# A change to a kernel

A Trainium2 kernel in raw Bass. Each change is traced through the code before it is run; then its result is given, and at the end why.

## The inputs

From the reference program:

~~~python
D_MODEL = 1024
BATCH = 1
SEQ = 256
DEPTH = 2
DEC_BATCH = 8
DEC_SEQ = 1
PAST_LEN = 2048
PAGE_SIZE = 128
N_EVEN = (DEPTH + 1) // 2
N_ODD = DEPTH // 2
MIX_A = D_MODEL // 2
MIX_B = D_MODEL - MIX_A
HG_HEAD_DIM = 128
HG_HEADS = MIX_A // HG_HEAD_DIM
GDN_HEAD_DIM = 128
GDN_HEADS = MIX_B // GDN_HEAD_DIM
GDN_CONV = 4
POOL_WINDOWS = (2, 4, 8, 16)
POOL_GROUPS = len(POOL_WINDOWS)
POOL_GROUP_DIM = D_MODEL // POOL_GROUPS
POOL_BUF = max(POOL_WINDOWS) - 1
D_FF = ((8 * D_MODEL // 3 + 127) // 128) * 128
IN_EVEN = 4 * MIX_A + 4 * MIX_B + 2 * GDN_HEADS
HG_CHUNK = 32
GDN_CHUNK = 64
EPS = 1e-6
kernel_name = 'hybrid_hgrn2_gdn_pool_decoder_step'
~~~

The reference program's inputs, by name, type and shape:

~~~text
x_prompt: float32 [1, 256, 1024]
x_sample: float32 [8, 1, 1024]
state_hgrn: float32 [1, 8, 4, 128, 128]
state_gdn: float32 [1, 8, 4, 128, 128]
state_gdn_conv: float32 [1, 8, 3, 1536]
state_pool: float32 [1, 8, 15, 1024]
hgrn_lb: float32 [1, 512]
w_in_even: float32 [1, 1024, 4104]
hgrn_norm_w: float32 [1, 128]
gdn_conv_w: float32 [1, 4, 1536]
gdn_a_log: float32 [1, 4]
gdn_dt_bias: float32 [1, 4]
gdn_norm_w: float32 [1, 128]
w_out_even: float32 [1, 1024, 1024]
pool_w_in: float32 [1, 1024, 1024]
pool_w_group: float32 [1, 4, 256, 256]
pool_scale: float32 [1, 1024]
norm_ffn1: float32 [2, 1024]
ffn1_w_gate: float32 [2, 1024, 2816]
ffn1_w_up: float32 [2, 1024, 2816]
ffn1_w_down: float32 [2, 2816, 1024]
norm_mix: float32 [2, 1024]
norm_ffn2: float32 [2, 1024]
ffn2_w_gate: float32 [2, 1024, 2816]
ffn2_w_up: float32 [2, 1024, 2816]
ffn2_w_down: float32 [2, 2816, 1024]
final_norm: float32 [1024]
~~~

## The kernel

This version passes the check below. Parts that the changes do not touch are left out, as marked.

~~~python
from contextlib import ExitStack
import numpy as np
import concourse.bass as bass
from concourse import mybir
F32 = mybir.dt.float32
F32R = mybir.dt.float32r
BF16 = mybir.dt.bfloat16
U16 = mybir.dt.uint16
ALU = mybir.AluOpType
ACT = mybir.ActivationFunctionType
P = 128
EPS = 1e-6
PROMPT, NSAMP = 256, 8
TOK = PROMPT + NSAMP
CH = PROMPT // P
D, DFF = 1024, 2816
KD, KF = D // P, DFF // P
BLK = 256
NB = DFF // BLK
HEADS, DH = 4, 128
MIX = D // 2
CONV = 4
CT = 3 * MIX // P
WINDOWS = (2, 4, 8, 16)
PBUF = max(WINDOWS) - 1
PAD = PBUF + 1
LEVELS = 7
SLOT = 1024
WARM, HOLD = 13, 8
RAW, SPL = 4, 4
LEAD = SPL - 1
READ = {1: 4, 2: 5, 4: 6, 5: 7}
GROUPS = (3, 2, 1, 0)
ORDER5 = (6, 7, 4, 5, 2, 3, 0, 1)
SUMB = (7, 5, 7, 7, 0, 2, 0)
POOLED = (8, 7, 8, 8, 7, 8, 7)
FFN_SLOTS = NB * 4 + KF
PROJ = [10, 11, 8, 9, 12, 13, 2, 3, 0, 1, 4, 5, 6, 7, 14, 15]
WO = [(0, 0), (1, 0), (0, 1), (1, 1), (2, 0), (2, 1), (3, 0), (3, 1)]
S_FFN = [0, FFN_SLOTS + 40, 2 * FFN_SLOTS + 40, 3 * FFN_SLOTS + 48]
S_PROJ = FFN_SLOTS
S_WOUT = S_PROJ + 32
S_PIN = 3 * FFN_SLOTS + 40
TOTAL = 4 * FFN_SLOTS + 48
assert S_PIN + 8 == S_FFN[3] and S_FFN[3] + FFN_SLOTS == TOTAL
C_NORM, C_SCALE, C_CONV, C_HGN, C_GDN, NPAR = 0, 56, 64, 112, 113, 114
def build(nc, A, O_):
# ... lines 48 to 51 left out
    FFN_W = [(f1g[0], f1u[0], f1d[0]), (f2g[0], f2u[0], f2d[0]),
             (f1g[1], f1u[1], f1d[1]), (f2g[1], f2u[1], f2d[1])]
    FFN_NORM = [0, 2, 3, 5]
    ctx = ExitStack()
    with ctx:
        def sb(name, shape, dt=F32, on=None):
            return (on or ctx).enter_context(nc.sbuf_tensor(name, shape, dt))
        def sem(name):
            return ctx.enter_context(nc.semaphore(name))
# ... lines 61 to 65 left out
        rstd = sb("rstd", [P, TOK])
        ident = sb("ident", [P, P])
        mean_w = sb("mean_w", [P, P])
        ones = sb("ones", [P, P])
# ... lines 70 to 74 left out
        WAB = sb("WAB", [P, KD, 8])
        SEL = sb("SEL", [P, 4, NSAMP])
# ... lines 77 to 84 left out
        XH = sb("XH", [P, KD * TOK])
        XL = sb("XL", [P, KD * TOK])
        HS1, HS2, TOTS = XL[:, 0:512], XL[:, 512:1024], XL[:, 1024:2048]
        PT = sb("PT", [P, 32, TOK])
        C = sb("C", [P, CT, TOK])
        O = sb("O", [P, KD, TOK])
        DEC = sb("DEC", [P, 8, P])
        AT = sb("AT", [P, 8, P])
# ... lines 93 to 95 left out
        TU = sb("TU", [P, 16, P])
        T = TU[:, 0:8, :]
        U = TU[:, 8:16, :]
        CROW = TU[:, :, :].rearrange("p i n -> p (i n)")[:, 0:CT * P]
        XVK = sb("XVK", [P, 24, P])
        X = XVK[:, 0:8, :]
        VT = XVK[:, 8:16, :]
        KT = XVK[:, 16:24, :]
        VN = sb("VN", [P, 8, P])
        KTf = KT.rearrange("p i n -> p (i n)")
        QK4 = KTf[:, 128:256].rearrange("p (h bh bl m) -> p h bh bl m", h=4, bh=2, bl=4)
        READS = KTf[:, 256:768]
        QE = sb("QE", [P, 4, P])
        S1 = sb("S1", [P, 4, P])
        S2 = sb("S2", [P, 4, P])
        PTf = PT[:, :, :].rearrange("p a b -> p (a b)")
        QP, KS = PTf[:, 16 * TOK:16 * TOK + 1024], PTf[:, 16 * TOK + 1024:16 * TOK + 2048]
        ATT = PTf[:, 16 * TOK + 2048:16 * TOK + 3072].rearrange("p (i n) -> p i n", n=P)
        HVT = PTf[:, 0:1024].rearrange("p (i n) -> p i n", n=P)
        HKT = PTf[:, 1024:2048].rearrange("p (i n) -> p i n", n=P)
        GG = sb("GG", [P, 4, TOK])
        SBUFS = sb("SBUFS", [P, 2, NSAMP, P])
        def SV(j):
            if j in (2, 3):
                return O[:, :, :].rearrange("p a t -> p (a t)")[:, (j - 2) * 1024:(j - 1) * 1024]\
                    .rearrange("p (b n) -> p b n", n=P)
            if j in (4, 5):
                return XH[:, (j - 4) * 1024:(j - 3) * 1024].rearrange("p (b n) -> p b n", n=P)
            return SBUFS[:, j % 2]
        RN = sb("RN", [P, TOK])
# ... lines 126 to 129 left out
        KVH = sb("KVH", [P, 2, 32], F32R)
        KV3 = sb("KV3", [P, 2, 3, 32])
        KM = sb("KM", [96, HEADS, P], F32R)
        VM = sb("VM", [96, NSAMP, P], F32R)
        fold = sb("fold", [96, 32])
        headm = sb("headm", [96, HEADS])
        diagm = sb("diagm", [96, NSAMP])
        WV = sb("WV", [P, 5, 32])
        CB = sb("CB", [P, CT, 24])
        SMALL = sb("SMALL", [P, 384])
        cnt = sb("cnt", [P, 4, 16])
        rinv = sb("rinv", [P, 3])
        GB = XVK[0:8, :, :].rearrange("p i n -> p (i n)")[:, 0:8 * TOK].rearrange("p (a t) -> p a t", a=8)
        ROWS2 = O[:, :, :].rearrange("p a b -> p (a b)")
        PBUFR = SBUFS[:, :, :, :].rearrange("p a b n -> p (a b n)")
        ps = ctx.enter_context(nc.psum_tensor("ps", [P, 8, 512], F32))
# ... lines 146 to 162 left out
        def st(name):
            if name not in stage_sem:
                stage_sem[name] = sem(name)
            return stage_sem[name]
# ... lines 167 to 171 left out
        def group_w(half):
            return (DEC, AT)[half][:, :, :].rearrange("p a b -> p (a b)").rearrange("p (a n) -> p a n", n=256)
        def tile_of(n, z):
            return ORDER5[z] if n == 5 else z
        def parts(n):
            return (x_hi, x_lo) if n == 1 else (xw_hi, xw_lo)
        def sum_bank(n):
            return SUMB[n]
        def v(base, i, per):
            return base if i is None else base + i * per
        def samples_stored(eng, bufs=range(6)):
            for r in bufs:
                eng.wait_ge(st(f"samp_out{r}"), 32 if r < 2 else 16)
        def mixer_space_free(eng):
            eng.wait_ge(st("stored"), 16 * 3)
            eng.wait_ge(st("hs2_out"), 16)
            samples_stored(eng)
        def half_cols(flat, l, side):
            return flat.rearrange("p (j two r) -> p j two r", two=2, r=1 << l)[:, :, side, :]
        @block.sync
        def _(sp):
            def load(s, src, i=None):
                if s >= RAW:
                    sp.wait_ge(lo_done, v(s - RAW + 1, i, 8))
                sp.dma_start(raw[:, s % RAW, :], src).then_inc(raw_in[s % RAW], 16)
            def cols(w, half, c0):
                return w[half * 512:(half + 1) * 512, :].rearrange("(k p) n -> p k n", p=P)[:, :, bass.ds(c0, BLK)]
            def load4(s, src, i=None):
                if s >= RAW:
                    sp.wait_ge(lo_done, v(s - RAW + 1, i, 8))
                sp.dma_start(raw[:, s % RAW, :].rearrange("p (k n) -> p k n", k=4), src)\
                    .then_inc(raw_in[s % RAW], 16)
# ... lines 204 to 233 left out
            for c in range(3):
# ... lines 235 to 237 left out
                else:
                    sp.dma_start(y_sample[:, 0, :], PTf[0:NSAMP, c * D:(c + 1) * D]).then_inc(st("y_out"), 16)
            sp.wait_ge(st("y_out"), 16 * 3)
        def even_scalar(act, tick, link, norm, root):
            A = nc.scalar
            def slots(lo, hi):
                for q in range(lo, hi):
                    tick(S_PROJ + q)
            def tap0(c0):
                act.wait_ge(p_ready, c0 // 2 + 2 if c0 == 8 else (2 if c0 == 4 else 4))
                for c in range(c0, c0 + 4):
                    w = C_CONV + (CONV - 1) * CT + c
                    ins = A.activation(C[:, c, 0:PROMPT], PT[:, 16 + c, 0:PROMPT], ACT.Identity, scale=par[:, w:w + 1])
                ins.then_inc(st("tap0"), 1)
# ... lines 252 to 254 left out
            act.wait_ge(st("conv_hist_T"), 1)
            A.copy(CB[:, :, :], ps[:, 6, 0:CT * 24].rearrange("p (c r) -> p c r", c=CT)).then_inc(st("conv_hist"), 1)
            tap0(4)
            act.wait_ge(st("gate_rows"), 1)
# ... lines 259 to 273 left out
            act.wait_ge(st("tok_T"), 1)
            A.copy(SMALL[:, 0:32], ps[:, 6, 0:32]).then_inc(st("gb_tok"), 1)
            act.wait_ge(st("conv"), 2)
            A.activation(C[:, 8:12, :], C[:, 8:12, :], ACT.Silu).then_inc(st("conv_silu"), 1)
            act.wait_ge(st("gb_rows_mm"), 1)
            A.activation(SMALL[:, 96:128], ps[:, 7, 0:32], ACT.Exp)
            A.copy(SMALL[:, 128:160], ps[:, 7, 32:64]).then_inc(st("bs"), 1)
            act.wait_ge(st("cum_mm"), 2)
            A.activation(QE[:, :, :], psA[:, 4:8, :], ACT.Exp)
# ... lines 283 to 291 left out
            def decay_state(j):
                act.wait_ge(st(f"samp_in{j if j < 6 else j - 6}"), 16 if j < 6 else 32)
                h = j % 4
                for b in range(NSAMP):
                    col = SMALL[:, 96 + 8 * h + b:97 + 8 * h + b] if j < 4 else GG[:, h, PROMPT + b:PROMPT + b + 1]
                    ins = A.activation(SV(j)[:, b, :], SV(j)[:, b, :], ACT.Identity, scale=col)
                ins.then_inc(st("samp_dec"), 1)
            act.wait_ge(st("bs"), 1)
            for j in range(4):
# ... lines 301 to 313 left out
            act.wait_ge(st("tiles_T"), 1)
            A.copy(VT[:, :, :], psB).then_inc(st("tiles_copied"), 1)
            slots(27, 28)
            A.activation(qpv, qa[:, :, 0:PROMPT], ACT.Silu)
            A.activation(SMALL[:, 224:256].rearrange("p (h b) -> p h b", h=4), qa[:, :, PROMPT:TOK],
                         ACT.Silu).then_inc(st("hg_in"), 1)
            slots(28, 30)
            act.wait_ge(st("samp_read"), 1)
            A.copy(READS, ps[:, 6, :]).then_inc(st("read_rows"), 1)
            slots(30, 31)
            act.wait_ge(st("tiles_T"), 3)
            act.wait_ge(st("hg_in"), 1)
            A.copy(HVT, psD).then_inc(st("tiles_copied"), 1)
            act.wait_ge(st("samp_vn"), 1)
            A.copy(KVH[:, 0, :].rearrange("p (h b) -> p h b", h=4), C[:, 4:8, PROMPT:TOK])
            A.copy(KVH[:, 1, :], WV[:, 0, :]).then_inc(st("kv_hi"), 1)
            slots(31, 32)
            gates = [lambda: A.activation(PT[:, 12:16, :], PT[:, 12:16, :], ACT.Sigmoid),
                     lambda: A.activation(PT[:, 28:32, :], PT[:, 28:32, :], ACT.Silu).then_inc(st("gates"), 1)]
            for l in range(1, LEVELS):
                act.wait_ge(st("inv_x"), l)
                if l == 1:
                    act.wait_ge(st("inv"), 1)
                A.copy(half_cols(Xf, l, 0), half_cols(psAf, l, 0)).then_inc(st("inv_xc"), 1)
                if l == 3:
                    act.wait_ge(p_ready, 16)
                    gates[0]()
                if l == 1:
                    act.wait_ge(st("kv3"), 1)
                    A.copy(KVH[:, 0, :], SMALL[:, 192:224])
                    A.copy(KVH[:, 1, :].rearrange("p (h b) -> p h b", h=4), PT[:, 8:12, PROMPT:TOK])\
                        .then_inc(st("kv_hi"), 1)
                if l == LEVELS - 1:
                    gates[1]()
                    act.wait_ge(st("gates"), 1)
                    A.activation(PT[:, 12:16, :], PT[:, 12:16, :], ACT.Identity, scale=par[:, C_HGN:C_HGN + 1])
                    A.activation(PT[:, 28:32, :], PT[:, 28:32, :], ACT.Identity, scale=par[:, C_GDN:C_GDN + 1])\
                        .then_inc(st("gates"), 1)
                if l in READ:
                    decay_state(READ[l])
                if l < LEVELS - 1:
                    act.wait_ge(st("inv_u"), l)
                    A.copy(U[:, :, :], psC).then_inc(st("inv"), 1)
            act.wait_ge(st("tiles_T"), 5)
            A.copy(HKT, psC).then_inc(st("tiles_copied"), 1)
            act.wait_ge(st("hs_mm"), 1)
            A.copy(HS1, ps[:, 2, :]).then_inc(st("hs1"), 1)
            act.wait_ge(st("s1_mm"), 1)
            A.copy(S1[:, :, :], psA[:, 0:4, :]).then_inc(st("s1"), 1)
            act.wait_ge(st("ho_mm"), 1)
            samples_stored(act, (2, 3))
            A.copy(O[:, 0:4, 0:PROMPT], psC.rearrange("p (h c) t -> p h (c t)", h=4)).then_inc(st("o_copied"), 1)
            act.wait_ge(st("o_copied"), 1)
            act.wait_ge(st("so"), 2)
            act.wait_ge(st("norm_ss"), 1)
            A.activation(hn[:, 0:4, :], O[:, 0:4, :], ACT.Square).then_inc(st("norm_sq"), 1)
# ... lines 370 to 372 left out
            act.wait_ge(st("o_mm"), 1)
            A.copy(O[:, 4:8, 0:P], psA[:, 0:4, :])
            A.copy(O[:, 4:8, P:2 * P], psA[:, 4:8, :]).then_inc(st("o_copied"), 1)
            act.wait_ge(st("o_copied"), 2)
            A.activation(hn[:, 4:8, :], O[:, 4:8, :], ACT.Square).then_inc(st("norm_sq"), 1)
# ... lines 378 to 380 left out
            for k in range(KD):
                if k % 4 == 0:
                    act.wait_ge(st("o_norm"), 2 * (k // 4) + 2)
                A.copy(x_hi[:, k, :], O[:, k, :]).then_inc(st("o_hi"), 1)
            for q in range(8):
                tick(S_WOUT + q)
# ... lines 387 to 389 left out
        def odd_scalar(act, tick, norm, root):
            tick(S_PIN)
            root(4)
            for q in range(1, 4):
                tick(S_PIN + q)
            for q in range(4, 8):
                tick(S_PIN + q)
            act.wait_ge(st("prow_T"), 1)
            nc.scalar.copy(C[0:23, 0:4, 0:256], ps[0:23, 0:2, :].rearrange("p b (i n) -> p (b i) n", n=256))\
                .then_inc(st("prow"), 1)
            norm(5)
        @block.scalar
        def _(act):
            chain = [0]
            def link(ins):
                chain[0] += 1
                ins.then_inc(act_chain, 1)
                act.wait_ge(act_chain, chain[0])
            def tick(s, i=None):
                w = s + LEAD
                if w >= TOTAL:
                    return
                if w >= SPL:
                    act.wait_ge(used, v(w - SPL + 1, i, 8))
                act.wait_ge(raw_in[w % RAW], v(16 * (w // RAW + 1), i, 16 * 8 // RAW))
                nc.scalar.copy(w_hi[:, w % SPL, :], raw[:, w % RAW, :]).then_inc(hi_done, 1)
            def square(n, z, d):
                act.wait_ge(x_done, 8 * n + z + 1)
                nc.scalar.activation(hn[:, d, :], x[:, d, :], ACT.Square).then_inc(sq_done, 1)
            def scaled(n, d):
                out = parts(n)[0][:, d, :] if n < 6 else XH[:, d * TOK:(d + 1) * TOK]
                nc.scalar.activation(out, x[:, d, :], ACT.Identity,
                                     scale=par[:, 8 * n + d:8 * n + d + 1]).then_inc(xwhi_done, 1)
            def norm(n, tiles=range(KD)):
                for z in tiles:
                    d = tile_of(n, z)
                    square(n, z, d)
                    scaled(n, d)
            def root(n):
                act.wait_ge(ss_done, n + 1)
                nc.scalar.activation(rstd[:, :], ps[:, sum_bank(n), 0:TOK], ACT.Sqrt, bias=eps[:, 0:1]).then_inc(root_done, 1)
            def ffn(n):
                s0, b0 = S_FFN[n], NB * n
                def silu(b, i=None):
                    act.wait_ge(gate_done, v(b + 1, i, 2))
                    if b:
                        act.wait_ge(prod_done, v(b, i, 2))
                    nc.scalar.activation(sg[:, :, :], pr[:, :, :], ACT.Silu).then_inc(silu_done, 1)
                def round_a(b, i=None):
                    act.wait_ge(prod_done, v(b + 1, i, 2))
                    f = 2 * (b - b0) if i is None else i * 4 + 2 * (b - b0)
                    nc.scalar.copy(a_hi[:, bass.ds(f, 2), :], pr[:, :, :]).then_inc(ahi_done, 1)
                def blk(b, i=None):
                    s = s0 + 4 * (b - b0)
# ... lines 444 to 469 left out
                tick(s1 + KF - 1)
            act.dma_start(PTf[0:NSAMP, 2 * D:3 * D], x_sample[:, 0, :]).then_inc(st("x_in2"), 16)
            for src, r in rows[:4]:
                act.dma_start(prow[8 * r:8 * r + 8, :], src.rearrange("(k p) -> k p", p=P)).then_inc(par_in, 16)
            for z in range(1, KD, 2):
                act.wait_ge(x_T, z + 1)
                nc.scalar.copy(x[:, z, :], ps[:, z, 0:TOK]).then_inc(st("x_odd"), 1)
            act.wait_ge(st("par_T"), 1)
            nc.scalar.copy(par[:, 0:C_CONV], ps[:, 0, TOK:TOK + C_CONV]).then_inc(st("par_ok"), 1)
            act.wait_ge(st("par_ok"), 1)
            act.wait_ge(const_done, 2)
# ... lines 481 to 495 left out
            act.wait_ge(st("par_T"), 2)
            nc.scalar.copy(par[:, C_CONV:NPAR], ps[:, 4, C_CONV:NPAR]).then_inc(st("par_ok"), 1)
            ffn(0)
            even_scalar(act, tick, link, norm, root)
# ... lines 500 to 513 left out
        def even_vector(dve, tick, link, residual, weighted, root_inverse):
            V = nc.vector
            def slots(lo, hi):
                for q in range(lo, hi):
                    tick(S_PROJ + q)
                    if q % 2 == 0 and q > 4:
                        evac(q // 2 - 1)
            def tap(c0, j):
                back = CONV - 1 - j
                for c in range(c0, c0 + 4):
                    w = C_CONV + j * CT + c
                    ins = V.scalar_tensor_tensor(C[:, c, back:PROMPT], PT[:, 16 + c, 0:PROMPT - back],
                                                 par[:, w:w + 1], C[:, c, back:PROMPT], ALU.mult, ALU.add)
                return ins
            def evac(n):
                dve.wait_ge(used, S_PROJ + 2 * n + 2)
                b, z = PROJ[n], 2 * ((n + 1) % 2)
                V.tensor_tensor(PT[:, 2 * b:2 * b + 2, :], ps[:, z:z + 2, 0:TOK], rstd2, ALU.mult)\
                    .then_inc(p_ready, 1)
# ... lines 533 to 545 left out
            link(V.tensor_tensor(GB[:, 7, :], ps[0:8, 7, 0:TOK], rstd[0:8, :], ALU.mult))
            V.tensor_scalar(GB[:, 0, :], GB[:, 7, :], ab8[:, 0:1], None, ALU.add).then_inc(st("gate_rows"), 1)
            dve.wait_ge(st("gate_rows"), 1)
            link(V.tensor_scalar(GB[:, 2, :], GB[:, 0, :], 0.0, None, ALU.max))
# ... lines 550 to 566 left out
            def wall(j):
                return par[:, C_CONV + j * CT:C_CONV + (j + 1) * CT].unsqueeze(2).broadcast_to([P, CT, NSAMP])
# ... lines 569 to 637 left out
            smp = slice(PROMPT, TOK)
            def hb(ap):
                return ap.rearrange("p (h b) -> p h b", h=4)
            vn, kq, tmp2 = WV[:, 0, :], WV[:, 1, :], WV[:, 2, :]
            V.tensor_tensor(hb(kq), C[:, 4:8, smp], C[:, 0:4, smp], ALU.mult).then_inc(st("samp_kq"), 1)
            dve.wait_ge(st("qk_zero"), 1)
            for bh in range(2):
                for y in range(2):
                    ins = V.tensor_copy(QK4[:, :, bh, :, 2 * bh + y],
                                        C[:, 4 * y:4 * y + 4, PROMPT + 4 * bh:PROMPT + 4 * bh + 4])
            ins.then_inc(st("qk4"), 1)
            rd = ps[:, 6, :].rearrange("p (h bl m) -> p h bl m", h=4, bl=4)[:, :, :, 0:4]\
                .rearrange("p h bl (bh y) -> p h bh bl y", bh=2)
            rdq = SMALL[:, 352:384]
            def hbb(ap):
                return ap.rearrange("p h (bh bl) -> p h bh bl", bh=2)
            def kv_parts(y, keys, values):
                dve.wait_ge(st("kv_hi"), y + 1)
                if y:
                    dve.wait_ge(st("kv_T"), 1)
                hi = KVH[:, :, :].bitcast(F32)
                k3, v3 = KV3[:, 0], KV3[:, 1]
                V.tensor_copy(k3[:, 0:2, :], hi[:, 0, :].unsqueeze(1).broadcast_to([P, 2, 32]))
                V.tensor_copy(v3[:, 0:3:2, :], hi[:, 1, :].unsqueeze(1).broadcast_to([P, 2, 32]))
                V.tensor_tensor(hb(k3[:, 2, :]), keys, hb(hi[:, 0, :]), ALU.subtract)
                V.tensor_tensor(hb(v3[:, 1, :]), values, hb(hi[:, 1, :]), ALU.subtract).then_inc(st("kv3"), 1)
            def kv_rows(y):
                dve.wait_ge(st("kv_T"), y + 1)
                if y:
                    dve.wait_ge(st("samp_outer"), 4)
                V.tensor_tensor(KM[:, :, :], ps[0:96, 7, 256:384].unsqueeze(1).broadcast_to([96, HEADS, P]),
                                headm[:, :].unsqueeze(2).broadcast_to([96, HEADS, P]), ALU.mult)
                V.tensor_tensor(VM[:, :, :], ps[0:96, 7, 384:512].unsqueeze(1).broadcast_to([96, NSAMP, P]),
                                diagm[:, :].unsqueeze(2).broadcast_to([96, NSAMP, P]), ALU.mult)\
                    .then_inc(st("kv_rows"), 1)
            idb = ident[:, :].unsqueeze(1).broadcast_to([P, 8, P])
            def mask(m):
                return lvl[:, m, :].bitcast(U16).unsqueeze(1).broadcast_to([P, 8, P])
# ... lines 676 to 684 left out
            V.copy_predicated(T[:, :, :], mask(LEVELS), psA).then_inc(st("inv_tc"), 1)
            dve.wait_ge(st("tok_T"), 1)
            dve.wait_ge(st("gb_rows_mm"), 1)
            V.memset(X[:, :, :], 0.0).then_inc(st("inv"), 1)
            slots(29, 30)
            dve.wait_ge(st("hg_in"), 1)
            link(V.tensor_scalar(SMALL[:, 224:256], SMALL[:, 224:256], DH ** -0.5, None, ALU.mult))
            V.tensor_tensor(WV[:, 3, :], SMALL[:, 192:224], SMALL[:, 224:256], ALU.mult).then_inc(st("samp_kq"), 1)
            V.tensor_scalar(QP, QP, DH ** -0.5, None, ALU.mult).then_inc(st("hg_q"), 1)
            slots(30, 31)
            V.memset(ATT[:, :, :], 0.0).then_inc(st("hg_merge"), 1)
            dve.wait_ge(st("read_T"), 1)
            V.tensor_copy(hbb(hb(rdq)), rd[:, :, :, :, 0])
            link(V.tensor_tensor(hbb(hb(tmp2)), hbb(C[:, 8:12, smp]), rd[:, :, :, :, 1], ALU.subtract))
            V.tensor_tensor(vn, tmp2, SMALL[:, 128:160], ALU.mult).then_inc(st("samp_vn"), 1)
            kv_parts(0, C[:, 4:8, smp], hb(vn))
            slots(31, 32)
            g = GG[:, :, 0:PROMPT]
            tots = []
# ... lines 704 to 726 left out
            def halves(m, l, side):
                return half_cols(lvl[:, m, :].bitcast(U16), l, side).unsqueeze(1)\
                    .broadcast_to([P, 8, P >> (l + 1), 1 << l])
            def merge(tile, m, l, side, flat):
                return V.copy_predicated(
                    tile.rearrange("p i (j two r) -> p i j two r", two=2, r=1 << l)[:, :, :, side, :],
                    halves(m, l, side),
                    flat.rearrange("p (i j two r) -> p i j two r", i=8, two=2, r=1 << l)[:, :, :, side, :])
            def new_state(j):
                dve.wait_ge(st("samp_dec"), j + 1)
                dve.wait_ge(st("samp_outer"), j + 1)
                V.tensor_tensor(SV(j), SV(j), psD, ALU.add).then_inc(st("samp_new"), 1)
            kv_rows(0)
            for r in range(LEVELS + 1):
# ... lines 741 to 755 left out
                    dve.wait_ge(st("inv"), r)
                    merge(U, r, r, 1, psAf).then_inc(st("inv"), 1)
                if r:
                    level_update(r - 1)
                new_state(r)
                if r == 1:
                    kv_parts(1, hb(SMALL[:, 192:224]), PT[:, 8:12, smp])
                if r == 3:
                    kv_rows(1)
            dve.wait_ge(st("tiles_T"), 4)
            V.tensor_tensor(KT[:, :, :], psA, SMALL[:, 80:88].unsqueeze(2).broadcast_to([P, 8, P]), ALU.mult)\
                .then_inc(st("kt"), 1)
            dve.wait_ge(st("vn_mm"), 1)
            V.tensor_tensor(VN[:, 0:4, :], psB[:, 0:4, :], beta[:, 0:4].unsqueeze(2).broadcast_to([P, 4, P]), ALU.mult)\
                .then_inc(st("vn"), 1)
            samples_stored(dve, (2, 3))
            dve.wait_ge(st("samp_kq_mm"), 2)
            dve.wait_ge(st("samp_read"), 5)
            V.tensor_tensor(WV[:, 2, :], ps[:, 7, 128:160], vn, ALU.mult)
            link(V.tensor_tensor(hb(WV[:, 4, :]), hb(ps[:, 7, 160:192]), PT[:, 8:12, smp], ALU.mult))
            V.tensor_tensor(O[:, 4:8, smp], hb(rdq), hb(WV[:, 2, :]), ALU.add).then_inc(st("so"), 1)
            V.tensor_tensor(O[:, 0:4, smp], hb(ps[:, 7, 0:32]), hb(WV[:, 4, :]), ALU.add).then_inc(st("so"), 1)
            totc = tots[-1].rearrange("p (h c) -> p h c", h=4)[:, :, 1:2].broadcast_to([P, 4, P])
            hs1v, hs2v = [a.rearrange("p (h n) -> p h n", h=4) for a in (HS1, HS2)]
            dve.wait_ge(st("hs1"), 1)
            dve.wait_ge(st("hg_lvl"), LEVELS + 1)
            link(V.tensor_tensor(hs2v, hs1v, totc, ALU.mult))
            dve.wait_ge(st("hs_mm"), 2)
            V.tensor_tensor(HS2, HS2, ps[:, 3, :], ALU.add).then_inc(st("hs2"), 1)
            dve.wait_ge(st("s1_mm"), 2)
            dve.wait_ge(st("ebt"), 1)
# ... lines 787 to 813 left out
            dve.wait_ge(st("s2_mm"), 1)
            V.tensor_tensor(S2[:, :, :], S2[:, :, :], psB[:, 4:8, :], ALU.add).then_inc(st("s2"), 1)
            gated(1)
            def out_ended(d):
                return used, S_WOUT + WO.index((d // 2, 1)) + 1
# ... lines 819 to 828 left out
        def odd_vector(dve, tick, link, residual, root_inverse):
            V = nc.vector
            W = PAD + TOK
# ... lines 832 to 875 left out
        def _(dve):
            chain = [0]
            def link(ins):
                chain[0] += 1
                ins.then_inc(dve_chain, 1)
                dve.wait_ge(dve_chain, chain[0])
            def tick(s, i=None):
                w = s + LEAD
                if w >= TOTAL:
                    return
                dve.wait_ge(hi_done, v(w + 1, i, 8))
                nc.vector.tensor_tensor(w_lo[:, w % SPL, :], raw[:, w % RAW, :],
                                        w_hi[:, w % SPL, :].bitcast(F32), ALU.subtract).then_inc(lo_done, 1)
            def residual(scale, ended, n=None, tiles=range(KD)):
                for z in tiles:
                    d = tile_of(n, z)
                    dve.wait_ge(*ended(d))
                    sc = scale if isinstance(scale, float) else scale[:, d:d + 1]
                    nc.vector.scalar_tensor_tensor(x[:, d, :], ps[:, (z + 2) % 8 if n == 5 else d, 0:TOK], sc, x[:, d, :], ALU.mult, ALU.add)\
                        .then_inc(x_done, 1)
                    if n is not None and n < 6 and z > tiles[0]:
                        weighted(n, z - 1)
                if n is not None and n < 6:
                    weighted(n, tiles[-1])
            def weighted(n, z):
                dve.wait_ge(xwhi_done, 8 * n + z + 1)
                d = tile_of(n, z)
                hi, lo = parts(n)
                nc.vector.scalar_tensor_tensor(lo[:, d, :], x[:, d, :], par[:, 8 * n + d:8 * n + d + 1],
                                               hi[:, d, :].bitcast(F32), ALU.mult, ALU.subtract)\
                    .then_inc(xwlo_done, 1)
            def root_inverse(n):
                dve.wait_ge(root_done, n + 1)
                nc.vector.reciprocal(rstd[:, :], rstd[:, :]).then_inc(rstd_done, 1)
                dve.wait_ge(rstd_done, n + 1)
            def ffn(n):
                s0, b0 = S_FFN[n], NB * n
                def gate(b, i=None):
                    dve.wait_ge(used, v(s0 + 4 * (b - b0) + 2, i, 8))
                    if b > b0:
                        dve.wait_ge(alo_done, v(b, i, 2))
                    st4 = 4 * ((b - b0 + (n == 3)) % 2)
                    nc.vector.tensor_tensor(pr[:, :, :], ps[:, st4:st4 + 2, 0:TOK], rstd2, ALU.mult)\
                        .then_inc(gate_done, 1)
                def factor(b, i=None):
                    dve.wait_ge(silu_done, v(b + 1, i, 2))
                    nc.vector.tensor_tensor(sg[:, :, :], sg[:, :, :], rstd2, ALU.mult).then_inc(sg_done, 1)
                def prod(b, i=None):
                    dve.wait_ge(sg_done, v(b + 1, i, 2))
                    dve.wait_ge(used, v(s0 + 4 * (b - b0) + 4, i, 8))
                    st4 = 4 * ((b - b0 + (n == 3)) % 2) + 2
                    nc.vector.tensor_tensor(pr[:, :, :], sg[:, :, :], ps[:, st4:st4 + 2, 0:TOK], ALU.mult)\
                        .then_inc(prod_done, 1)
                def lo_a(b, i=None):
                    dve.wait_ge(ahi_done, v(b + 1, i, 2))
                    f = 2 * (b - b0) if i is None else i * 4 + 2 * (b - b0)
                    nc.vector.tensor_tensor(a_lo[:, bass.ds(f, 2), :], pr[:, :, :],
                                            a_hi[:, bass.ds(f, 2), :].bitcast(F32), ALU.subtract)\
                        .then_inc(alo_done, 1)
# ... lines 935 to 1012 left out
            nc.vector.reciprocal(rinv[:, 0:2], ps[:, 1, 0:2])
            nc.vector.reciprocal(rinv[0:NSAMP, 2:3], ps[0:NSAMP, 1, 2:3]).then_inc(rstd_done, 1)
            dve.wait_ge(rstd_done, 7)
            dve.wait_ge(st("y_T"), 2)
            nc.vector.tensor_scalar(PTf[:, D:2 * D].rearrange("p (a b) -> p a b", a=2), ps[:, 4:6, :], rinv[:, 1:2],
                                    None, ALU.mult).then_inc(st("y_ok1"), 1)
        def even_tensor(pe, mm, three, blk_slot, first_slots, xw_slot):
# ... lines 1020 to 1023 left out
            def slots(lo, hi):
                for q in range(lo, hi):
                    n = q // 2
                    if n >= 2 and q % 2 == 0:
                        pe.wait_ge(p_ready, n - 1)
                    blk_slot(S_PROJ + q, q % 2, 2 * ((n + 1) % 2))
# ... lines 1030 to 1104 left out
            def key_query(y):
                pe.wait_ge(st("samp_kq"), y + 1)
                mm(ps[:, 7, 128 + 32 * y:160 + 32 * y], ones[:, :], WV[:, 1 + 2 * y, :], start=True, stop=True)\
                    .then_inc(st("samp_kq_mm"), 1)
            def kv_rows(y):
                pe.wait_ge(st("kv3"), y + 1)
                if y:
                    pe.wait_ge(st("kv_rows"), 1)
                for z in range(2):
                    ins = tr(ps[0:96, 7, 256 + 128 * z:384 + 128 * z], KV3[:, z].rearrange("p a b -> p (a b)"),
                             ident[:, :])
                ins.then_inc(st("kv_T"), 1)
# ... lines 1117 to 1119 left out
            slots(28, 29)
            pe.wait_ge(st("samp_dec"), 4)
            pe.wait_ge(st("qk4"), 1)
            for h in range(4):
                for bh in range(2):
                    for bl in range(4):
                        ins = mm(ps[32 * bl:32 * bl + 4, 6, h * P:(h + 1) * P], QK4[:, h, bh, bl, :],
                                 SV(h)[:, 4 * bh + bl, :], start=bh == 0, stop=bh == 1)
            ins.then_inc(st("samp_read"), 1)
            slots(29, 30)
            pe.wait_ge(st("read_rows"), 1)
            for h in range(4):
                ins = tr(ps[:, 6, h * P:(h + 1) * P], READS[:, h * P:(h + 1) * P], ident[:, :])
            ins.then_inc(st("read_T"), 1)
            slots(30, 31)
            pe.wait_ge(p_ready, 15)
            for i, (h, c) in enumerate(hc):
                ins = tr(psD[:, i, :], PT[:, 8 + h, c * P:(c + 1) * P], ident[:, :])
            ins.then_inc(st("tiles_T"), 1)
            slots(31, 32)
            kv_rows(0)
            pe.wait_ge(p_ready, 16)
            for r in range(LEVELS + 1):
# ... lines 1143 to 1150 left out
                    pe.wait_ge(st("tiles_copied"), 2)
                else:
                    pe.wait_ge(st("hg_lvl"), r)
                    pe.wait_ge(st("hg_merge"), r + 1)
                    if r >= 2:
                        pe.wait_ge(st("inv"), min(r, LEVELS - 1))
                for i in range(8):
                    ins = mm(psC[:, i, :], KS[:, i * P:(i + 1) * P], QP[:, i * P:(i + 1) * P], start=True, stop=True)
                ins.then_inc(st("hg_att"), 1)
                if inverse:
                    pe.wait_ge(st("inv_xc"), r)
                    pe.wait_ge(st("inv"), r)
                    for i in range(8):
                        l, m = (U, X) if r < LEVELS - 1 else (X, U)
                        ins = mm(psA[:, i, :], l[:, i, :], m[:, i, :], start=True, stop=True)
                    ins.then_inc(st("inv_t" if r < LEVELS - 1 else "inv_u"), 1)
                if r == 2:
                    key_query(1)
                    kv_rows(1)
                pe.wait_ge(st("kv_rows"), r // 4 + 1)
                if r - 1 in READ:
                    j = READ[r - 1]
                    pe.wait_ge(st("samp_dec"), j + 1)
                    for b in range(NSAMP):
                        c = 8 * (j - 4) + b
                        ins = mm(ps[:, 7, c:c + 1], SV(j)[:, b, :], SMALL[:, 224 + c:225 + c], start=True, stop=True)
                    ins.then_inc(st("samp_read"), 1)
                if r:
                    pe.wait_ge(st("samp_new"), r)
                vm = VM[:, :, :].rearrange("p b n -> p (b n)")
                for y in range(2):
                    ins = mm(ps[:, 2 + y, :], KM[:, r % 4, :], vm[:, 512 * y:512 * (y + 1)], start=True, stop=True)
                ins.then_inc(st("samp_outer"), 1)
                if 1 <= r < LEVELS - 1:
                    pe.wait_ge(st("inv_tc"), r + 1)
                    pe.wait_ge(st("hg_merge"), r + 2)
                    for i in range(8):
                        ins = tr(psC[:, i, :], T[:, i, :], ident[:, :])
                    ins.then_inc(st("inv_u"), 1)
            pe.wait_ge(st("inv"), LEVELS)
            for i, (c, h) in enumerate(ch):
                ins = tr(psA[:, i, :], C[:, 4 + h, c * P:(c + 1) * P], ident[:, :])
            ins.then_inc(st("tiles_T"), 1)
            pe.wait_ge(st("hg_lvl"), LEVELS + 1)
            pe.wait_ge(st("hg_merge"), LEVELS + 2)
            for i in range(8):
                ins = tr(psC[:, i, :], KS[:, i * P:(i + 1) * P], ident[:, :])
            ins.then_inc(st("tiles_T"), 1)
            for h in range(4):
                ins = mm(psB[:, h, :], U[:, h, :], VT[:, h, :], start=True, stop=True)
            ins.then_inc(st("vn_mm"), 1)
            pe.wait_ge(st("tiles_copied"), 2)
            pe.wait_ge(st("tiles_copied"), 3)
            pe.wait_ge(st("samp_new"), 8)
            for y in range(2):
                for h in range(4):
                    ins = mm(ps[:, 2 + y, h * P:(h + 1) * P], HKT[:, 2 * h + y, :], HVT[:, 2 * h + y, :], start=True,
                             stop=True)
# ... lines 1209 to 1229 left out
            def mean_squares(y, bank):
                pe.wait_ge(st("norm_sq"), y + 2)
                for d in range(4):
                    ins = mm(ps[0:4, bank, 0:TOK], emean[:, d, 0:4], hn[:, 4 * y + d, :], start=d == 0, stop=d == 3)
                ins.then_inc(st("norm_ss"), 1)
            def factors(y, f):
                pe.wait_ge(st("norm_r"), y + 2)
                for h in range(4):
                    ins = mm(ps[:, 4 * y + h, 0:TOK], ident[:, h:h + 1].broadcast_to([P, P]), f, start=True,
                             stop=True)
                ins.then_inc(st("norm_bc"), 1)
# ... lines 1241 to 1248 left out
            ins.then_inc(st("o_mm"), 1)
            pe.wait_ge(st("so"), 2)
            for h in range(4):
                ins = mm(psB[:, 4 + h, :], KT[:, 4 + h, :], VN[:, 4 + h, :], start=True, stop=True)
# ... lines 1253 to 1270 left out
        def odd_tensor(pe, mm, three, first_slots, xw_slot):
            tr = nc.tensor.transpose
            W = PAD + TOK
# ... lines 1274 to 1305 left out
        def _(pe):
            mm = nc.tensor.matmul
            def three(out, s, c0, hi, lo, first, last):
                wh = w_hi[:, s % SPL, c0:c0 + P]
                wl = w_lo[:, s % SPL, c0:c0 + P]
                mm(out, wh, hi, start=first, stop=False)
                mm(out, wh, lo, start=False, stop=False)
                return mm(out, wl, hi, start=False, stop=last)
            def blk_slot(s, half, banks, i=None, k_wait=None, hi=x_hi, lo=x_lo, order=range(KD)):
                pe.wait_ge(lo_done, v(s + 1, i, 8))
                for k in order[4 * half:4 * half + 4]:
                    if k_wait:
                        pe.wait_ge(*k_wait(k))
                    for j in range(2):
                        ins = three(ps[:, banks + j, 0:TOK], s, k % 4 * BLK + j * P, hi[:, k, :], lo[:, k, :],
                                    k == order[0], k == order[-1])
                ins.then_inc(used, 1)
                return ins
            def xw_slot(s, half, banks, n=None, i=None):
                order = ORDER5 if n == 5 else range(KD)
                blk_slot(s, half, banks, i, n is not None and (lambda k: (xwlo_done, 8 * n + order.index(k) + 1)),
                         *parts(n), order)
            def norm(n):
                alone = POOLED[n] < KD
                if alone:
                    pe.wait_ge(sq_done, 8 * n + KD)
                    mm(ps[:, sum_bank(n), 0:TOK], mean_w[:, :], hn[:, KD - 1, :], start=True, stop=False)
                pe.wait_ge(pooled, n + 1)
                mm(ps[:, sum_bank(n), 0:TOK], mean_w[:, :], hn[:, tile_of(n, 0), :], start=not alone, stop=True)\
                    .then_inc(ss_done, 1)
            def first_slots(s, banks, n):
                pe.wait_ge(x_done, 8 * n + (4 if n == 5 else banks + 2))
                xw_slot(s, 0, banks, n)
                xw_slot(s + 1, 1, banks, n)
                norm(n)
            def opening(banks):
# ... lines 1342 to 1351 left out
                pe.wait_ge(st("conv_par_in"), 16 * 3)
                nc.tensor.transpose(ps[:, 4, 0:NPAR], prow[0:NPAR, :], ident[0:NPAR, 0:NPAR]).then_inc(st("par_T"), 1)
                xw_slot(2, 0, banks + 2)
                xw_slot(3, 1, banks + 2)
# ... lines 1356 to 1384 left out
                def down(f, ds, i=None):
                    hi, lo = (a_hi[:, f, :], a_lo[:, f, :]) if i is None else \
                        [a[:, bass.ds(i * 8 + f, 1), :].rearrange("p a t -> p (a t)") for a in (a_hi, a_lo)]
                    for d in ds:
                        ins = three(ps[:, d, 0:TOK], s1 + f, d * P, hi, lo, f == 0, f == KF - 1)
                    return ins
# ... lines 1391 to 1438 left out
            def back(c, half):
                n = P if c < CH else NSAMP
                for d in range(4 * half, 4 * half + 4):
                    ins = nc.tensor.transpose(ps[0:n, 2 + 2 * c + half, d % 4 * P:(d % 4 + 1) * P],
                                              XH[:, d * TOK + c * P:d * TOK + c * P + n], ident[:, :])
                return ins
# ... lines 1445 to 1461 left out
        def _(pool):
            G = nc.gpsimd
            n_chain = [0]
            def link(ins):
                n_chain[0] += 1
                ins.then_inc(pool_chain, 1)
                pool.wait_ge(pool_chain, n_chain[0])
# ... lines 1469 to 1480 left out
            def sum_squares(n):
                acc = hn[:, tile_of(n, 0), :]
                pool.wait_ge(sq_done, 8 * n + 1)
                for z in range(1, POOLED[n]):
                    pool.wait_ge(sq_done, 8 * n + z + 1)
                    ins = G.tensor_tensor(acc, acc, hn[:, tile_of(n, z), :], ALU.add)
                    if z < POOLED[n] - 1:
                        link(ins)
                ins.then_inc(pooled, 1)
# ... lines 1490 to 1513 left out
            for gi, w in enumerate(WINDOWS):
                link(G.affine_select(out=SEL[:, gi, :], in_=SEL[:, gi, :], compare_op=ALU.is_ge, fill=0.0,
                                     base=-(PBUF - (w - 1)), pattern=[[-PBUF, NSAMP]], channel_multiplier=1))
                ins = G.affine_select(out=SEL[:, gi, :], in_=SEL[:, gi, :], compare_op=ALU.is_ge, fill=0.0,
                                      base=PBUF - 1, pattern=[[PBUF, NSAMP]], channel_multiplier=-1)
            ins.then_inc(st("consts"), 1)
            outs = [0]
            def store(dst, src):
                outs[0] += 16
                pool.dma_start(dst, src).then_inc(st("stored"), 16)
# ... lines 1524 to 1537 left out
            def load_state(j):
                src = (state_gdn if j < 4 else state_hgrn)[0, :, j % 4]
                pool.dma_start(SV(j), src.rearrange("b k v -> k b v")).then_inc(st(f"samp_in{j if j < 6 else j - 6}"), 16)
            load_state(0)
            load_state(1)
            pool.wait_ge(st("conv_hist_T"), 1)
            load_state(2)
            load_state(3)
            G.memset(KTf[:, 128:256], 0.0).then_inc(st("qk_zero"), 1)
            pool.wait_ge(st("crow"), 1)
            pool.dma_start(conv_p[0, 0], CROW[0:3, :]).then_inc(st("conv_rows_out"), 16)
            pool.dma_start(conv_s[0, :, CONV - 2, :], CROW[3:11, :]).then_inc(st("conv_rows_out"), 16)
            pool.wait_ge(used, S_PROJ + 32)
            load_state(4)
            load_state(5)
            for j in range(8):
                pool.wait_ge(st("samp_new"), j + 1)
                dst = (gdn_s if j < 4 else hg_s)[0, :, j % 4]
                pool.dma_start(dst.rearrange("b k v -> k b v"), SV(j)).then_inc(st(f"samp_out{j if j < 6 else j - 6}"), 16)
                if 1 <= j <= 2:
                    pool.wait_ge(st(f"samp_out{j - 1}"), 16)
# ... lines 1559 to 1569 left out
            samples_stored(pool, (0, 1))
            pool.dma_start(PBUFR[0:NSAMP * PBUF, 0:D], state_pool[0].rearrange("b r n -> (b r) n"))\
                .then_inc(st("pbuf_in"), 16)
            sum_squares(4)
            pool.wait_ge(st("prow"), 1)
            prows = C[:, 0:4, 0:256]
            store(pool_p[0, 0].rearrange("t (a n) -> t a n", a=4), prows[0:PBUF])
            store(pool_s[0, :, PBUF - 1, :].rearrange("t (a n) -> t a n", a=4), prows[PBUF:PBUF + NSAMP])
            sum_squares(5)
            sum_squares(6)
            pool.wait_ge(st("stored"), outs[0])
_INS = ["x_prompt", "x_sample", "state_hgrn", "state_gdn", "state_gdn_conv", "state_pool", "w_in_even",
# ... lines 1582 to 1584 left out
_OUTS = [(1, PROMPT, D), (NSAMP, 1, D), (1, 1, HEADS, DH, DH), (1, 1, HEADS, DH, DH), (1, 1, CONV - 1, 3 * MIX),
         (1, 1, PBUF, D), (1, NSAMP, HEADS, DH, DH), (1, NSAMP, HEADS, DH, DH), (1, NSAMP, CONV - 1, 3 * MIX),
         (1, NSAMP, PBUF, D)]
def kernel(**inputs):
    from concourse import bacc
    from concourse.bass_utils import run_bass_kernel_spmd
    nc = bacc.Bacc("TRN2", target_bir_lowering=False, num_devices=1)
    arrays, ins, outs = {}, [], []
    for name in _INS:
        a = np.ascontiguousarray(inputs[name])
        arrays[f"in_{name}"] = a
        ins.append(nc.dram_tensor(f"in_{name}", a.shape, mybir.dt.from_np(a.dtype), kind="ExternalInput").ap())
    for i, shape in enumerate(_OUTS):
        outs.append(nc.dram_tensor(f"out_{i}", shape, F32, kind="ExternalOutput").ap())
# ... lines 1599 to 1602 left out
~~~

## The check

Each version is built for the chip and then run in the instruction-level simulator with its race detector on. The run must end, and the outputs must be finite and agree with the reference within bounds. A version can fail by a data race, a semaphore race, a deadlock, NaN or inf, wrong values, a read of memory that it has not written, or a refusal by the build. The simulator fills memory that was never written with NaN and refuses most reads of bytes that still belong to an earlier tile. The race detector takes semaphore waits and drains, with what follows from them, as order. Queue order serves between TensorE's matmuls and transposes, except in the row-tile case below; on another engine it does not order a compute instruction's write after an earlier compute instruction's read, whatever the distance. It also counts as data races, when nothing orders them, two engines on one PSUM bank and 32-partition quadrant, reads included; two matmuls from different row tiles of one tiling mode into one bank and quadrant; and two Pool instructions in which different Q7 cores both read or both write the same 16 partitions, the cores being counted from each operand's start partition. A wait on an engine's compute instruction covers its earlier compute instructions. Most reads of SBUF or PSUM bytes last written under another tensor's name are refused, padding included.

## Change 1, to the kernel above

~~~diff
--- before.py
+++ after.py
@@ -105,6 +105,8 @@
         KTf = KT.rearrange("p i n -> p (i n)")
         QK4 = KTf[:, 128:256].rearrange("p (h bh bl m) -> p h bh bl m", h=4, bh=2, bl=4)
         READS = KTf[:, 256:768]
+        HQ4 = KTf[:, 768:896].rearrange("p (y z bh bl m) -> p y z bh bl m", y=2, z=2, bh=2, bl=4)
+        HREADS = (KTf[:, 896:1024], KTf[:, 0:128])
         QE = sb("QE", [P, 4, P])
         S1 = sb("S1", [P, 4, P])
         S2 = sb("S2", [P, 4, P])
@@ -330,6 +332,9 @@
             slots(31, 32)
             gates = [lambda: A.activation(PT[:, 12:16, :], PT[:, 12:16, :], ACT.Sigmoid),
                      lambda: A.activation(PT[:, 28:32, :], PT[:, 28:32, :], ACT.Silu).then_inc(st("gates"), 1)]
+            def read_rows(y):
+                act.wait_ge(st("samp_read"), y + 2)
+                A.copy(HREADS[y], ps[:, 6, 128 * y:128 * y + 128]).then_inc(st("read_rows"), 1)
             for l in range(1, LEVELS):
                 act.wait_ge(st("inv_x"), l)
                 if l == 1:
@@ -345,6 +350,7 @@
                         .then_inc(st("kv_hi"), 1)
                 if l == LEVELS - 1:
                     gates[1]()
+                    read_rows(1)
                     act.wait_ge(st("gates"), 1)
                     A.activation(PT[:, 12:16, :], PT[:, 12:16, :], ACT.Identity, scale=par[:, C_HGN:C_HGN + 1])
                     A.activation(PT[:, 28:32, :], PT[:, 28:32, :], ACT.Identity, scale=par[:, C_GDN:C_GDN + 1])\
@@ -354,6 +360,8 @@
                 if l < LEVELS - 1:
                     act.wait_ge(st("inv_u"), l)
                     A.copy(U[:, :, :], psC).then_inc(st("inv"), 1)
+                if l == 3:
+                    read_rows(0)
             act.wait_ge(st("tiles_T"), 5)
             A.copy(HKT, psC).then_inc(st("tiles_copied"), 1)
             act.wait_ge(st("hs_mm"), 1)
@@ -691,6 +699,18 @@
             link(V.tensor_scalar(SMALL[:, 224:256], SMALL[:, 224:256], DH ** -0.5, None, ALU.mult))
             V.tensor_tensor(WV[:, 3, :], SMALL[:, 192:224], SMALL[:, 224:256], ALU.mult).then_inc(st("samp_kq"), 1)
             V.tensor_scalar(QP, QP, DH ** -0.5, None, ALU.mult).then_inc(st("hg_q"), 1)
+            dve.wait_ge(st("qk_zero"), 2)
+            hq = SMALL[:, 224:256].rearrange("p (y z bh bl) -> p y z bh bl", y=2, z=2, bh=2)
+            for z in range(2):
+                for bh in range(2):
+                    ins = V.tensor_copy(HQ4[:, :, z, bh, :, 2 * z + bh], hq[:, :, z, bh, :])
+            ins.then_inc(st("qk4"), 1)
+            rdh = SMALL[:, 256:288].rearrange("p (y z bh bl) -> p y z bh bl", y=2, z=2, bh=2)
+            def read_columns(y):
+                dve.wait_ge(st("read_T"), y + 2)
+                V.tensor_copy(rdh[:, y].rearrange("p z bh bl -> p (z bh) bl"),
+                              ps[:, 6, 256 + 128 * y:384 + 128 * y].rearrange("p (bl m) -> p m bl", bl=4)[:, 0:4, :])\
+                    .then_inc(st("qk4"), 1)
             slots(30, 31)
             V.memset(ATT[:, :, :], 0.0).then_inc(st("hg_merge"), 1)
             dve.wait_ge(st("read_T"), 1)
@@ -762,6 +782,9 @@
                     kv_parts(1, hb(SMALL[:, 192:224]), PT[:, 8:12, smp])
                 if r == 3:
                     kv_rows(1)
+                if r == 5:
+                    read_columns(0)
+            read_columns(1)
             dve.wait_ge(st("tiles_T"), 4)
             V.tensor_tensor(KT[:, :, :], psA, SMALL[:, 80:88].unsqueeze(2).broadcast_to([P, 8, P]), ALU.mult)\
                 .then_inc(st("kt"), 1)
@@ -770,11 +793,11 @@
                 .then_inc(st("vn"), 1)
             samples_stored(dve, (2, 3))
             dve.wait_ge(st("samp_kq_mm"), 2)
-            dve.wait_ge(st("samp_read"), 5)
+            dve.wait_ge(st("qk4"), 4)
             V.tensor_tensor(WV[:, 2, :], ps[:, 7, 128:160], vn, ALU.mult)
             link(V.tensor_tensor(hb(WV[:, 4, :]), hb(ps[:, 7, 160:192]), PT[:, 8:12, smp], ALU.mult))
             V.tensor_tensor(O[:, 4:8, smp], hb(rdq), hb(WV[:, 2, :]), ALU.add).then_inc(st("so"), 1)
-            V.tensor_tensor(O[:, 0:4, smp], hb(ps[:, 7, 0:32]), hb(WV[:, 4, :]), ALU.add).then_inc(st("so"), 1)
+            V.tensor_tensor(O[:, 0:4, smp], hb(SMALL[:, 256:288]), hb(WV[:, 4, :]), ALU.add).then_inc(st("so"), 1)
             totc = tots[-1].rearrange("p (h c) -> p h c", h=4)[:, :, 1:2].broadcast_to([P, 4, P])
             hs1v, hs2v = [a.rearrange("p (h n) -> p h n", h=4) for a in (HS1, HS2)]
             dve.wait_ge(st("hs1"), 1)
@@ -1157,6 +1180,10 @@
                 for i in range(8):
                     ins = mm(psC[:, i, :], KS[:, i * P:(i + 1) * P], QP[:, i * P:(i + 1) * P], start=True, stop=True)
                 ins.then_inc(st("hg_att"), 1)
+                if r in (4, 7):
+                    y = r // 7
+                    pe.wait_ge(st("read_rows"), y + 2)
+                    tr(ps[:, 6, 256 + y * P:256 + (y + 1) * P], HREADS[y], ident[:, :]).then_inc(st("read_T"), 1)
                 if inverse:
                     pe.wait_ge(st("inv_xc"), r)
                     pe.wait_ge(st("inv"), r)
@@ -1168,12 +1195,15 @@
                     key_query(1)
                     kv_rows(1)
                 pe.wait_ge(st("kv_rows"), r // 4 + 1)
-                if r - 1 in READ:
-                    j = READ[r - 1]
-                    pe.wait_ge(st("samp_dec"), j + 1)
-                    for b in range(NSAMP):
-                        c = 8 * (j - 4) + b
-                        ins = mm(ps[:, 7, c:c + 1], SV(j)[:, b, :], SMALL[:, 224 + c:225 + c], start=True, stop=True)
+                if r in (3, 6):
+                    y = r // 6
+                    pe.wait_ge(st("samp_dec"), 6 + 2 * y)
+                    pe.wait_ge(st("qk4"), 2 + y)
+                    for z in range(2):
+                        for bh in range(2):
+                            for bl in range(4):
+                                ins = mm(ps[32 * bl:32 * bl + 4, 6, y * P:(y + 1) * P], HQ4[:, y, z, bh, bl, :],
+                                         SV(4 + 2 * y + z)[:, 4 * bh + bl, :], start=z + bh == 0, stop=z + bh == 2)
                     ins.then_inc(st("samp_read"), 1)
                 if r:
                     pe.wait_ge(st("samp_new"), r)
@@ -1196,6 +1226,7 @@
             for i in range(8):
                 ins = tr(psC[:, i, :], KS[:, i * P:(i + 1) * P], ident[:, :])
             ins.then_inc(st("tiles_T"), 1)
+            pe.wait_ge(st("qk4"), 4)
             for h in range(4):
                 ins = mm(psB[:, h, :], U[:, h, :], VT[:, h, :], start=True, stop=True)
             ins.then_inc(st("vn_mm"), 1)
@@ -1544,6 +1575,7 @@
             load_state(2)
             load_state(3)
             G.memset(KTf[:, 128:256], 0.0).then_inc(st("qk_zero"), 1)
+            G.memset(KTf[:, 768:896], 0.0).then_inc(st("qk_zero"), 1)
             pool.wait_ge(st("crow"), 1)
             pool.dma_start(conv_p[0, 0], CROW[0:3, :]).then_inc(st("conv_rows_out"), 16)
             pool.dma_start(conv_s[0, :, CONV - 2, :], CROW[3:11, :]).then_inc(st("conv_rows_out"), 16)
~~~

### Trace

1. Hunks in order.
- Views: `HQ4` = KTf 768:896, `HREADS` = KTf 896:1024 and KTf 0:128.
- Scalar: `read_rows(y)` copies `ps[:, 6, 128y:128y+128]` to `HREADS[y]` and increments `read_rows`; y=1 runs at l=6, y=0 at the end of l=3.
- Vector: waits `qk_zero` 2, fills HQ4, increments `qk4`; `read_columns(y)` goes from bank 6 to SMALL 256:288, at r=5 and after the loop.
- Vector: the wait `samp_read` 5 becomes `qk4` 4; the O addend moves from `ps[:, 7, 0:32]` to SMALL 256:288.
- Tensor: transposes at r=4 and 7 into bank 6 columns 256:384 and 384:512; the four-pass bank-7 reads become reads at r=3 and 6 into bank 6 columns 0:128 and 128:256; a wait `qk4` 4 precedes `psB`.
- Pool: a second memset with a second `qk_zero` increment.

2. Shapes. HQ4 has 2·2·2·4·m = 128 columns, so m=4. QK4 is 128:256 and READS 256:768, so the KTf pieces are disjoint and end at 1024. The write `HQ4[:, :, z, bh, :, 2 * z + bh]` is [P,2,4] with strides 64 and 4; its source `hq[:, :, z, bh, :]` is [P,2,4] with strides 16 and 1. SMALL 224:256 is ordered (h b), and h=2y+z, b=4bh+bl agrees with "(y z bh bl)".

3. Is HQ4 fully written before the matmul reads it? Pool writes all 128 columns with `G.memset(KTf[:, 768:896], 0.0)`, and DVE waits `qk_zero` 2 before writing its columns. Both increments come from Pool, ahead of its `crow` wait. The older DVE wait for `qk_zero` 1 concerns the first memset, and the one for 2 needs both. The source SMALL 224:256 was scaled under `link(...)`, which waits for completion, so this is no bare same-engine read after write.

4. Values. For y=0 at r=3 the order is (z,bh) = (0,0) with start, (0,1), (1,0), (1,1) with stop. `start=z + bh == 0` and `stop=z + bh == 2` each hold once. Each pass has one nonzero stationary column, m=2z+bh, so row 32bl+2z+bh receives q(h,b) against SV(4+2y+z)[4bh+bl], and the zero columns add nothing. Does one start clear another open group? The four bl groups sit in quadrants 0 to 3, and the PSUM page of the Trainium skill makes the zero region bank × written quadrants, so they are independent. K is 128 throughout, so there are no differing row tiles.

5. The copy takes all 128 partitions, though only 4 rows per quadrant are new. Are the other 28 rows NaN? Bank 6 was filled on all partitions and all 512 columns by `tr(ps[:, 6, h * P:(h + 1) * P], READS...)`. Start clears bits, not data, so those rows stay finite. The identity product sends them to columns 32bl+m with m≥4, which `[:, 0:4, :]` discards.

6. Column order on return. `"p (bl m) -> p m bl"` gives [P,4,4] with m=2z+bh; the target `p (z bh) bl` is the same order. y adds 16, so SMALL 256:288 ends as (h b), as `hb(SMALL[:, 256:288])` expects.

7. Is the state read decayed and not yet updated? ACT decays j=4,5 at l=1,2 and j=6,7 at l=4,5. PE r=3 waits `samp_dec` 6; r=6 waits 8. `new_state(4)` waits `samp_outer` 5, issued at PE r=4, after r=3's reads; `new_state(5)` waits 6. For j=6 the count 7 comes from r=6's outer product, which follows that trip's reads in the code; j=7 needs 8. MATMULs start and complete in program order by the TensorE page, so each increment covers the reads.

8. Bank 6 ordering, y=0. DVE's GDN reads of `rd` precede its `kv_rows(0)`; PE r=3 waits `kv_rows` 1 before its first new matmul. ACT waits `samp_read` 2 and then reads. The transpose at r=4 waits `read_rows` 2. DVE waits `read_T` 2 and reads 256:384.

9. Bank 6 ordering, y=1. Could r=6's matmuls meet DVE's r=5 read? PE waits `qk4` 2+1=3. The increments are QK4 1, HQ4 2, read_columns(0) 3, read_columns(1) 4, all on DVE, so 3 is exactly that read. ACT's second copy waits `samp_read` 3 (1 GDN, 2 at r=3, 3 at r=6) and so follows it too. PE r=7 waits `read_rows` 3; DVE waits `read_T` 3. `psB[:, h, :]` takes the space next: `pe.wait_ge(st("qk4"), 4)` stands before it. The definition of psB is left out, but the bank-6 and bank-7 reading fits every printed use.

10. Deadlock at l=3/r=4? ACT's read_rows(0) comes after `inv_u` 3, which PE issues at the end of r=3, after the increment to `samp_read` 2. It therefore runs through, and PE r=4 receives `read_rows` 2 before needing any l=4 product at that point.

11. Deadlock at l=6/r=6? ACT gives `inv_xc` 6 and then waits `samp_read` 3. PE before that needs `hg_lvl` 6, `hg_merge` 7, `inv_xc` 6, `inv` 6 (memset 1 plus U copies l=1..5), `kv_rows` 2, `samp_dec` 8 and `qk4` 3. None comes from ACT after read_rows(1). DVE's 3 comes after new_state(5), which needs `samp_outer` 6 from PE r=5. The chain moves forward. Lines 1143 to 1150 and 741 to 755 are left out; the printed waits show no backward edge.

12. Deadlock at the tail? PE r=7 waits `samp_new` 7, from new_state(6). DVE finishes new_state(7) on `samp_outer` 8, then waits `read_T` 3, already issued in r=7 before that outer product. PE waits `qk4` 4 only after the loop. DVE's own later waits, `tiles_T` 4 and `vn_mm` 1, follow its increment to 4, so nothing circles.

13. Removed wait: `samp_read` 5 could never be met now, with only three increments; it is gone from the printed text. `qk4` 4 on DVE covers its own writes of SMALL 256:288 and the earlier ones of rdq, closing the read after write that the VectorE page says needs a semaphore. Bank 7 reads keep `samp_kq_mm` 2; PE's later bank-7 `psB[:, 4+h]` waits `so` 2.

14. Reuse of KTf. GB covers XVK columns 0:2112 on partitions 0:8, so KTf 0:64 overlaps HREADS[1]. ACT writes that at l=6, behind `samp_read` 3, far beyond `tok_T` and `gb_rows_mm`. All these views belong to XVK, so among them no other tensor's name enters. The later `KT` write waits `tiles_T` 4, after PE's last reads of HQ4 and HREADS. Other users of SMALL 256:288 or KTf 768:1024 in left-out lines cannot be seen; no printed line touches those bytes in between.

15. Legality. The Pool operand is SBUF only; the ACT and DVE reads of PSUM are fp32 with one PSUM input each; the output starts at partition 32bl are quadrant starts. The final addition now takes two SBUF inputs that both start at partition 0.

16. No fault follows from the printed lines. The riskiest new access is the r=6 matmul into bank 6 beside DVE's read of the first columns, closed by `pe.wait_ge(st("qk4"), 2 + y)`. The remaining doubt is unseen use of SMALL 256:288. The forecast is a pass.

Verdict before the run: it passes the check (chance of passing: 87 in 100).

### Result

The version passed the check. It also gave the right result on a Trainium2 chip.

## Why change 1 passed

A near version failed with a data race:

~~~text
PsumBankConflict: PSUM bank conflict (core 0): PE WRITE(ps) and the earlier DVE READ(ps) both use PSUM bank 6, partitions 0-31, and nothing orders them: the earlier instruction is DVE instruction #384 and engine PE is only synchronized with DVE instructions through #382.
Prior Instruction I-2806 : DVE TensorCopy wait:S[read_T]>=2 out=[dt.float32@SMALL_set+256:[[384, 128], [1, 16]]] in=[dt.float32@ps_set+3328:[[4096, 128], [1, 4], [32, 4]]]  update:S[qk4]++1
[cut]
~~~

From that version to this one:

~~~diff
--- before.py
+++ after.py
@@ -1199,5 +1199,5 @@
                     y = r // 6
                     pe.wait_ge(st("samp_dec"), 6 + 2 * y)
-                    pe.wait_ge(st("qk4"), 2)
+                    pe.wait_ge(st("qk4"), 2 + y)
                     for z in range(2):
                         for bh in range(2):
~~~

The riskiest place is PSUM bank 6 in trip r=6. There PE writes columns 128:256 (`y * P:(y + 1) * P` with y=1) while DVE's `read_columns(0)` reads columns 256:384 of the same bank. The columns differ, but the PSUM page's rule goes by bank and 32-partition quadrant, reads included, so the two need an order.

`pe.wait_ge(st("qk4"), 2 + y)` gives it. DVE increments `qk4` for QK4 (1), HQ4 (2), `read_columns(0)` (3) and `read_columns(1)` (4). At r=6 y is 1, so PE waits for 3, which is the completion of that read.

The near version waited for 2 in both trips, which only covers the HQ4 fill. Its message names the pair's DVE side: a TensorCopy reading `ps_set+3328` and writing `SMALL_set+256`, with `update:S[qk4]++1`. 3328 is 6·512+256, the block of bank 6 that the r=4 transpose writes. The PE side is given as a write to bank 6, partitions 0-31; it is likely the first r=6 read matmul. PE was synchronized only through DVE #382, and the read is #384.

The later bank-6 read, `read_columns(1)`, is followed by `pe.wait_ge(st("qk4"), 4)` before `psB[:, h, :]` is written. The definition of psB is left out; if its first four blocks are bank 6, this wait orders that pair in the same way.

The trace in hindsight. Step 9 decided it: it counted the `qk4` increments 1 to 4 and found that PE's wait for 3 is exactly `read_columns(0)`. The near version's message confirms that this line was the one needed.

Step 9's "`psB[:, h, :]` takes the space next" rests on a left-out definition, as the step admits. The printed uses fit it: the outer products in banks 2 and 3 are what `new_state` reads as psD, and psA and psC are written in the trips in which bank 6 holds the reads.

Steps 10 and 11 rested partly on left-out lines for deadlock, and step 14 for other uses of SMALL 256:288; the pass settles both for the simulator, and the chip run gave the right result.

To carry over. When new matmuls reuse a PSUM bank that another engine still reads in other columns, check that a wait covers that read, for example by its own increment or by that of a later compute instruction of that engine, because the conflict goes by bank and quadrant, not by column.
